# A change to a kernel

A Trainium2 kernel in Tile. Each change is traced through the code before it is run; then its result is given, and at the end why.

## The inputs

From the reference program:

~~~python
D_MODEL = 1024
BATCH = 1
SEQ = 1024
DEPTH = 2
CTX_LEN = 256
GRID_W = 64
N_MIXERS = 2
N_ATTN_LAYERS = (DEPTH + 1) // 2
N_SSD_LAYERS = DEPTH // 2
EPS = 1e-6
ATTN_HEAD_DIM = 64
ATTN_HEADS = D_MODEL // ATTN_HEAD_DIM
ATTN_KV_HEADS = 4
ATTN_GROUP = ATTN_HEADS // ATTN_KV_HEADS
ATTN_WIDTH = ATTN_HEADS * ATTN_HEAD_DIM
ATTN_KV_WIDTH = ATTN_KV_HEADS * ATTN_HEAD_DIM
ATTN_IN = 2 * ATTN_WIDTH + 2 * ATTN_KV_WIDTH
WINDOW = 128
BLOCK = 128
ROPE_BASE = 10000.0
SSD_WIDTH = 2 * D_MODEL
SSD_HEAD_DIM = 64
SSD_HEADS = SSD_WIDTH // SSD_HEAD_DIM
SSD_GROUPS = 8
SSD_HEADS_PER_GROUP = SSD_HEADS // SSD_GROUPS
SSD_STATE = 128
SSD_CONV = 5
SSD_CHUNK = 128
SSD_CONV_DIM = SSD_WIDTH + 2 * SSD_GROUPS * SSD_STATE
SSD_IN = SSD_WIDTH + SSD_CONV_DIM + 2 * SSD_HEADS
kernel_name = "hybrid_swa_ssd_diffusion_prefix"
_drawn_inputs = setup_inputs
def setup_inputs(seed: int = 0) -> dict:
    key = jax.random.key(seed)
    ks = jax.random.split(key, 20)
    f32 = jnp.float32
    nrm = lambda k, shape, s: jax.random.normal(k, shape, f32) * s
    dt0 = jnp.exp(jax.random.uniform(ks[12], (N_SSD_LAYERS, 2, SSD_HEADS), f32,
                                     math.log(1e-3), math.log(1e-1)))
    return {
        'x': nrm(ks[0], (BATCH, SEQ, D_MODEL), 1.0),
        'c': nrm(ks[1], (BATCH, D_MODEL), 1.0),
        'ctx': nrm(ks[2], (BATCH, CTX_LEN, D_MODEL), 1.0),
        'c_ctx': nrm(ks[3], (D_MODEL,), 1.0),
        'w_ada': nrm(ks[4], (DEPTH, D_MODEL, 3 * D_MODEL), 0.5 * D_MODEL ** -0.5),
        'b_ada': nrm(ks[5], (DEPTH, 3 * D_MODEL), 0.02),
        'attn_w_in': nrm(ks[6], (N_ATTN_LAYERS, D_MODEL, ATTN_IN), D_MODEL ** -0.5),
        'attn_sink': nrm(ks[7], (N_ATTN_LAYERS, ATTN_HEADS), 0.5),
        'attn_w_out': nrm(ks[8], (N_ATTN_LAYERS, ATTN_WIDTH, D_MODEL), ATTN_WIDTH ** -0.5),
        'ssd_w_in': nrm(ks[9], (N_SSD_LAYERS, D_MODEL, SSD_IN), D_MODEL ** -0.5),
        'ssd_conv_w': nrm(ks[10], (N_SSD_LAYERS, SSD_CONV, SSD_CONV_DIM), SSD_CONV ** -0.5),
        'ssd_conv_b': nrm(ks[11], (N_SSD_LAYERS, SSD_CONV_DIM), 0.02),
        'ssd_dt_bias': dt0 + jnp.log(-jnp.expm1(-dt0)),
        'ssd_a_log': jnp.log(jax.random.uniform(ks[13], (N_SSD_LAYERS, 2, SSD_HEADS), f32, 1.0, 16.0)),
        'ssd_d': 1.0 + nrm(ks[14], (N_SSD_LAYERS, SSD_HEADS), 0.1),
        'ssd_norm_w': 1.0 + nrm(ks[15], (N_SSD_LAYERS, SSD_WIDTH), 0.1),
        'ssd_w_out': nrm(ks[16], (N_SSD_LAYERS, SSD_WIDTH, D_MODEL), SSD_WIDTH ** -0.5),
        'final_norm_w': 1.0 + nrm(ks[17], (D_MODEL,), 0.1),
    }
def setup_inputs(seed=0):
    import zlib
    import numpy as np
    out = dict(_drawn_inputs(seed))
    spreads = {}
    factors = {'ctx': 3.868, 'attn_sink': 8.0, 'ssd_conv_b': 6.717, 'ssd_d': 4.949}
    for name, (base, spread) in spreads.items():
        noise = np.random.default_rng([zlib.crc32(name.encode()), seed]).standard_normal(out[name].shape)
        drawn = base * np.exp(spread * noise) if base else spread * noise
        out[name] = __import__('jax').numpy.asarray(drawn.astype(out[name].dtype))
    for name, factor in factors.items():
        out[name] = (out[name] * factor).astype(out[name].dtype)
    return out
~~~

## The kernel

This version passes the check below. Parts that the changes do not touch are left out, as marked.

~~~python
from collections import deque
from contextlib import ExitStack
import concourse.bass as bass
import concourse.tile as tile
from concourse import mybir
from concourse._compat import with_exitstack
from concourse.masks import make_identity
F32 = mybir.dt.float32
BF16 = mybir.dt.bfloat16
F32R = mybir.dt.float32r
AF = mybir.ActivationFunctionType
ALU = mybir.AluOpType
PSUM = bass.MemoryType.PSUM
DRAM = bass.MemoryType.DRAM
P = 128
D = 1024
KT = D // P
LAT = 1024
CTX = 256
EPS = 1e-6
# ... lines 21 to 27 left out
G = 8
R = 4
HP = 64
NST = 128
NCH = LAT // P
NCC = CTX // P
SW = 2048
BUFS = dict(
    wr=2, wh=2, wl=2, arow=1, rr512=2, sqt=3, ut=3, ar=3, ah=2, al=2,
# ... lines 37 to 43 stand in the diff
AHEAD = 1
PACE = 4
PARTS = 8
SLACK = (0, 0, 0)
# ... lines 48 to 59 stand in the diff
        self.q, self.late, self.now, self.lag = deque(), deque(), 0.0, 0.0
    def extend(self, steps):
        self.q.extend(steps)
    append = lambda self, step: self.q.append(step)
    def pop(self):
        if not self.q:
            self.late.popleft()[1]()
            return
        f = self.q.popleft()
        if isinstance(f, tuple):
            self.late.extend((self.now + f[0], x) for x in f[1])
        else:
            f()
    def run(self, cost):
        self.now += cost
        self.lag += cost
        while self.lag >= POST and self.q:
            self.pop()
# ... lines 78 to 80 left out
    def drain(self, n):
        while n and (self.q or self.late):
            self.pop()
# ... lines 84 to 86 left out
class Kernel:
# ... lines 88 to 91 left out
    def pool(self, name, bufs=1, space=None, ctx=None, side=None):
# ... lines 93 to 98 left out
    def t(self, pool, shape, dt, tag, bufs=None):
        self.n += 1
        kw = {"bufs": bufs or BUFS.get(tag, 1)}
        return pool.tile(shape, dt, tag=tag, name=f"{tag}_{self.n}", **kw)
# ... lines 103 to 107 left out
        self.dr = self.pool("dram", space=DRAM)
        cp = self.cp
        self.ident = t(cp, [P, P], F32, "ident")
        make_identity(nc, self.ident)
        self.ones = t(cp, [P, P], F32, "ones")
# ... lines 113 to 115 left out
        self.mhalf = t(cp, [P, 4], F32, "mhalf")
# ... lines 117 to 131 left out
    def load_cond(self, p):
# ... lines 133 to 136 left out
        nc.scalar.activation(th, cc, AF.Tanh, scale=0.5)
        nc.vector.tensor_scalar_mul(cc, cc, 0.5)
        cs = self.csf = t(cp, [P, KT, 2], F32, "cs")
        nc.vector.scalar_tensor_tensor(cs, in0=th, scalar=1.0, in1=cc, op0=ALU.add, op1=ALU.mult)
# ... lines 141 to 145 left out
    def adaln_cols(self, blocks, pool, ps):
        nc, t = self.nc, self.t
        st = {}
# ... lines 149 to 156 left out
                    nc.tensor.matmul(st["ps"][32 * j : 32 * j + 32], self.cs[:, k, :], st[j], start=k == 0, stop=k == KT - 1)
        def fin():
            row = t(self.pq, [P, 512], F32, "qf")
# ... lines 160 to 178 left out
    def load_w(self, src, kt=KT, cols=P, eng=None, pool=None):
# ... lines 180 to 182 left out
    def mm3(self, ps, pairs, first=True, last=True):
# ... lines 184 to 190 left out
    def load_halves(self, src, eng=None):
        return [self.load_w(src[:, e * 512 : (e + 1) * 512], 4, eng=eng) for e in range(2)]
    def proj_h(self, pspool, ws, rH, rL, i, tag="pj", m=P):
        out = []
        for _ in self.proj_g(out, pspool, ws, rH, rL, i, tag, m):
            pass
        return out[0]
    def proj_g(self, out, pspool, ws, rH, rL, i, tag="pj", m=P, parts=1):
        n = TT[i][1]
        e = KT // len(ws)
        ps = self.t(pspool, [P, 1024 if tag == "S" else 512], F32, tag)
# ... lines 202 to 209 left out
        ps = self.t(pspool, [P, 512], F32, "pj")
# ... lines 211 to 215 left out
    def sumsq(self, pool, parts, n):
        nc = self.nc
        acc = self.t(pool, [P, n], F32, "sqa")
# ... lines 219 to 227 left out
        self.uH[i] = self.t(self.up, [P, KT, TT[i][1]], F32R, f"uH{i}")
        self.uL[i] = self.t(self.up, [P, KT, TT[i][1]], F32R, f"uL{i}")
    def modulate(self, layer, h, r, i, k, pool=False):
# ... lines 231 to 233 left out
        sc, sh = m[:, 8 + k, c : c + 1], m[:, k, c : c + 1]
# ... lines 235 to 253 left out
        self.uH, self.uL = [None] * 3, [None] * 3
        cw = ExitStack()
        wvp = self.pool("wv", ctx=cw)
        self.cs = t(wvp, [P, KT, 32], F32, "cs32")
# ... lines 258 to 285 left out
    def rstd_c(self, pool, acc, n, width, size=512, rout=None, dout=None):
        nc, t, ps = self.nc, self.t, self.psA
# ... lines 288 to 291 left out
    def rstd_n(self, pool, pn, n, width, size=512, rout=None, dout=None):
        nc, t, ps = self.nc, self.t, self.psA
# ... lines 294 to 297 left out
        dg = t(*(dout or (pool, [P, 512], F32, "sqt"))).rearrange("p (b n) -> p b n", b=4)[:, :nb]
        nc.vector.tensor_tensor(dg, self.ident.unsqueeze(1).broadcast_to([P, nb, P]), rc.unsqueeze(2).broadcast_to([P, nb, P]), op=ALU.mult)
# ... lines 300 to 304 left out
    def norm0(self, c0, p):
        nc, t, a = self.nc, self.t, self.a
        ps, u, m = self.psA, self.up, self.mod[0]
# ... lines 308 to 337 left out
        st = {}
        def strips(k):
# ... lines 340 to 343 left out
            row = t(p1, [P, 2 * P], F32, "arow", 2)
            nc.scalar.copy(row, st[k][:, : 2 * P])
            st[k] = st[k], row
        def sums(k):
            x, row = st.pop(k)
# ... lines 349 to 351 left out
        def spread(i, rc, n):
            nb = n // P
            nc.gpsimd.tensor_tensor(rc[:, :nb], rc[:, :nb], self.mhalf[:, :nb], op=ALU.pow)
            dg = t(p1, [P, 512], F32, "sqt", 2).rearrange("p (b n) -> p b n", b=4)[:, :nb]
# ... lines 356 to 367 left out
        acc = t(p1, [P, 512], F32, "sqa", 1)
        nc.scalar.activation(acc, hs[0][0], AF.Square)
        for k in range(1, KT):
            sq = t(p1, [P, 512], F32, "sqt", 2)
# ... lines 372 to 385 left out
        pj = [t(ps, [P, 512], F32, "pj") for _ in range(G0)]
# ... lines 387 to 456 left out
        nc.vector.stream_shuffle(b, ps, mask=[(j + 16) % 32 for j in range(32)])
# ... lines 458 to 498 left out
    def qkvg(self, p, wk, wvp):
        nc, t, a = self.nc, self.t, self.a
        ps = self.psA
# ... lines 502 to 536 left out
        def fill(m):
            for f in ada[:m]:
                f()
            del ada[:m]
# ... lines 541 to 554 left out
        ps = self.psA
# ... lines 556 to 594 left out
    def att_back(self, p, st, oH, oL, tick):
        nc, t = self.nc, self.t
        ps = self.psA
        j, b, i, o, kb, sms, sg, rs = st
        pv = t(ps, [P, 512], F32, "pv")
        for x, bb in enumerate(kb):
            pt = t(ps, [P, R, P], F32, "pt")
# ... lines 602 to 612 left out
        pt = t(ps, [P, 512], F32, "pt")
# ... lines 614 to 625 left out
    def attention(self, c0, ckv):
        nc, t, a = self.nc, self.t, self.a
        ps = self.psA
# ... lines 629 to 645 left out
        def out_steps(i):
# ... lines 647 to 656 left out
            def one(m):
# ... lines 658 to 675 left out
                else:
                    sq = t(p, [P, n], F32, "ut")
# ... lines 678 to 681 left out
                        nc.gpsimd.tensor_tensor(st["acc"], st["acc"], sq, op=ALU.add)
            def rstd_last(p):
# ... lines 684 to 690 left out
                dg = t(p, [P, n], F32, "ut").rearrange("p (b n) -> p b n", b=4)
# ... lines 692 to 711 left out
        fill = {2: pr[:QC], 0: pr[QC:], 1: out_steps(2) + out_steps(0)}
# ... lines 713 to 719 left out
        def tick(flush=False):
            nonlocal cur, nxt
            seen[i] += 1
            while done[i] < (total[i] if flush else min(total[i], -(-total[i] * seen[i] // count[i]))):
                with self.tc.high_priority(offset=-300), self.tc.issue_after(self.last[max(-len(self.last), -PACE)]):
                    if cur is None:
# ... lines 726 to 729 left out
                        src = next((fill[y] for y in (2, 0, 1)[(2, 0, 1).index(i) :] if fill[y]), None)
# ... lines 731 to 757 left out
        with ExitStack() as c1:
# ... lines 759 to 764 left out
            for n, x in enumerate(steps[:-1]):
                if n + ahead < len(steps) - 1:
                    next(steps[n + ahead])
                for _ in x:
                    pass
            self.dt_context()
            for _ in steps[-1]:
                pass
        BUFS.update(wr=2, wh=2, wl=2)
        if "u1" in self.dump:
            for i, (s, n) in enumerate(TT):
                self.dump_split("u1", self.uH[i], self.uL[i], i, n, s)
# ... lines 777 to 779 left out
    def ssd_consts(self, p):
        nc, t, a = self.nc, self.t, self.a
        ps = self.psA
        NT = NCH + NCC
# ... lines 784 to 786 left out
        self.cb = t(p, [P, 32], F32, "cb")
        nc.sync.dma_start(self.cb, a["conv_b"])
        nc.vector.tensor_scalar_mul(self.cb, self.cb, 0.5)
        self.nw = t(p, [P, 16], F32, "nw")
# ... lines 791 to 799 stand in the diff
        self.vo = t(p, [P, NCH, 32], F32, "vo")
        self.eal = t(p, [P, 64, NT], F32, "eal")
        self.before = t(p, [P, P], mybir.dt.int32, "before")
        nc.vector.memset(self.before, 1)
        nc.gpsimd.affine_select(out=self.before, in_=self.before, pattern=[[-1, P]], compare_op=ALU.is_gt, fill=0, base=0, channel_multiplier=1)
    def dt_setup(self):
# ... lines 806 to 811 stand in the diff
        h, l = [t(q, [P, KT, 64], F32R, x) for x in ("wdth", "wdtl")]
        nc.scalar.copy(h, wr)
        nc.vector.tensor_sub(l, wr, h)
        self.wdt = h, l
# ... lines 816 to 825 left out
        nc.scalar.copy(w["h"], raw)
        nc.vector.tensor_sub(w["l"], raw, w["h"])
    def dt_part(self, pj, tokens, n, lo):
        for k in range(KT):
            for y, (w, u) in enumerate(((0, self.uH), (0, self.uL), (1, self.uH))):
                self.nc.tensor.matmul(pj[:64, :n], self.wdt[w][:, k, :], tokens(u, k), start=k + y == 0, stop=k == KT - 1 and y == 2)
                yield n * N512 / 512
    def dt_quad(self, pj, d, f, n, lo):
        row = 64 * d + 32 * f
        return self.nc.scalar.activation(self.dts[row : row + 32, lo : lo + n], pj[32 * d : 32 * d + 32, :n], AF.Identity, bias=self.db[row : row + 32])
    def dt_context(self):
        pj = self.t(self.psA, [P, 512], F32, "pt")
        for _ in self.dt_part(pj, lambda u, k: u[2][:, k, :], CTX, 512):
# ... lines 839 to 848 left out
    def dt_chain(self):
# ... lines 850 to 855 left out
        nc.scalar.activation(w4, w1, AF.Tanh, scale=-0.5)
# ... lines 857 to 868 left out
        nc.vector.scalar_tensor_tensor(dt, in0=dt, scalar=0.0, in1=w1, op0=ALU.max, op1=ALU.add)
        ln, da, acs = w2, w1, w3
        nc.vector.tensor_scalar_max(ln, dt, 1.0e-38)
        nc.scalar.activation(ln, ln, AF.Ln)
        nc.vector.tensor_scalar(out=da, in0=dt, scalar1=self.al, scalar2=None, op0=ALU.mult)
        nc.vector.tensor_tensor_scan(out=acs[:64], data0=keep[:64], data1=da[:64], initial=0.0, op0=ALU.mult, op1=ALU.add)
        nc.vector.tensor_tensor_scan(out=acs[64:, ::-1], data0=keep[64:, ::-1], data1=da[64:, ::-1], initial=0.0, op0=ALU.mult, op1=ALU.add)
        av = acs.rearrange("p (c n) -> p c n", n=P)
# ... lines 877 to 879 left out
        for d in range(2):
            for f in range(2):
                nc.sync.dma_start(self.acs_d[0][32 * d : 32 * d + 32, 512 * f : 512 * f + 512], acs[64 * d + 32 * f : 64 * d + 32 * f + 32, :512])
        nc.vector.tensor_sub(ln, ln, acs)
        dd = w1
        nc.vector.tensor_sub(dd.rearrange("p (c n) -> p c n", n=P), tot.unsqueeze(2).broadcast_to([P, 5, P]), av)
        nc.scalar.activation(et, tot, AF.Exp)
        for d in range(2):
            for f in range(2):
                row = slice(64 * d + 32 * f, 64 * d + 32 * f + 32)
                nc.sync.dma_start(self.eal_d[0][32 * d : 32 * d + 32, 4 * f : 4 * f + 4], et[row, :4])
                nc.sync.dma_start(self.eal_d[0][32 * d : 32 * d + 32, 8 + f : 9 + f], et[row, 4:])
# ... lines 892 to 913 stand in the diff
        nc = self.nc
        steps = [lambda: nc.scalar.activation(acc[:, lo:hi], raw[:, lo:hi], AF.Identity, scale=self.cw[:, x, 2:3], bias=self.cb[:, x : x + 1])]
        def tap(j):
            a, b = max(lo, 2 - j), min(hi, n + 2 - j)
            nc.vector.scalar_tensor_tensor(acc[:, a:b], in0=raw[:, a + j - 2 : b + j - 2], scalar=self.cw[:, x, j : j + 1], in1=acc[:, a:b], op0=ALU.mult, op1=ALU.add)
        return steps + [lambda j=j: tap(j) for j in (0, 1, 3, 4)]
    def silu(self, raw, acc):
        nc = self.nc
        return [lambda: nc.scalar.activation(raw, acc, AF.Tanh),
                lambda: nc.vector.scalar_tensor_tensor(acc, in0=raw, scalar=1.0, in1=acc, op0=ALU.add, op1=ALU.mult)]
    def front(self, g, st, post, first=None):
        nc, t, a = self.nc, self.t, self.a
        ps, p, pf = self.psA, self.ps_, self.pf
        uH, uL = self.uH, self.uL
        def weights(src, kt, cols):
            w = {}
            raw = t(self.wp, [P, kt, cols], F32, "wr")
            nc.sync.dma_start(raw, src.rearrange("p (k c) -> p k c", k=kt))
            def high():
                w["h"] = t(self.wp, [P, kt, cols], F32R, "wh")
                nc.scalar.copy(w["h"], raw)
            def low():
                w["l"] = t(self.wp, [P, kt, cols], F32R, "wl")
                nc.vector.tensor_sub(w["l"], raw, w["h"])
            w["steps"] = [high, low]
            return w
        def need(w):
            while "l" not in w:
                post.pop()
# ... lines 943 to 949 stand in the diff
                for x in range(lo, hi):
                    nc.tensor.transpose(raw[:, x * P : (x + 1) * P], acc[:, x * P : (x + 1) * P], self.ident)
            def ev(d, lo, hi):
                nc.scalar.copy(d[:, :, o : o + P], raw[:, lo * P : hi * P].rearrange("p (c n) -> p c n", n=P))
            for d, lo, hi in dst:
                steps.append(lambda lo=lo, hi=hi: tr(lo, hi))
                steps.append(lambda d=d, lo=lo, hi=hi: ev(d, lo, hi))
            return [(LATE, steps)]
        tiles = [(16 + g, "bT"), (2 * g, 0), (2 * g + 1, 1), (24 + g, "cT")]
        st["xn"] = [t(p, [P, 4, R * HP], F32, "xn4") for _ in range(2)] + [t(p, [P, NCC, R * HP], F32, "xn2")]
        st["bn"] = [t(p, [P, 4, NST], F32, "bn4") for _ in range(2)] + [t(p, [P, NCC, NST], F32, "bn2")]
        st["sz"] = []
        loads = [wx(x) for x, _ in tiles] + [wz(0), wz(1)]
        w = first or loads[0]()
        if first is None:
            post.extend(w["steps"])
        skip = 0
        if g == 0:
            skip = 2
            ws = [w, loads[1]()]
            post.extend(ws[1]["steps"])
            raws = [t(ps, [P, LAT], F32, "pj2") for _ in range(2)]
            accs = [t(p, [P, LAT], F32, "bT"), t(pf, [P, LAT], F32, "cacc")]
            def products(dst, w, r, cost):
                for k in range(KT):
                    for y, (l, u) in enumerate(((w["h"], uH), (w["h"], uL), (w["l"], uH))):
# ... lines 976 to 994 left out
        for n, (x, kind) in list(enumerate(tiles))[skip:]:
            need(w)
            cur, w = w, loads[n + 1]()
            nat = {"bT": ("bn", 0), 0: ("xn", 0), 1: ("xn", P)}.get(kind)
            wh, wl = cur["h"], cur["l"]
            if nat:
                raw = t(ps, [P, 512], F32, "psD")[:, :CTX]
                for k in range(KT):
                    for y, (l, r) in enumerate(((wh, uH), (wh, uL), (wl, uH))):
                        nc.tensor.matmul(raw, l[:, k, :], r[2][:, k, :], start=k + y == 0, stop=k == KT - 1 and y == 2)
                        yield N256
                acc = t(pf, [P, CTX], F32, "cctx")
                post.extend(self.taps(x, raw, acc, 0, CTX, CTX) + self.silu(raw, acc) + natural(raw, acc, [(st[nat[0]][2], 0, 2)], nat[1], 2))
            raw = t(ps, [P, LAT], F32, "pj2")
            acc = t(pf, [P, LAT], F32, "cacc") if nat and kind != "bT" else t(p, [P, LAT], F32, kind)
            for k in range(KT):
                for y, (l, r) in enumerate(((wh, uH), (wh, uL), (wl, uH))):
                    for i in range(2):
                        nc.tensor.matmul(raw[:, 512 * i : 512 * i + 512], l[:, k, :], r[i][:, k, :], start=k + y == 0, stop=k == KT - 1 and y == 2)
                        yield N512
                if k == 3:
                    post.extend(w["steps"])
            post.extend(self.taps(x, raw, acc, 0, LAT, LAT) + self.silu(raw, acc))
            if nat:
                post.extend(natural(raw, acc, [(st[nat[0]][i], 4 * i, 4 * i + 4) for i in range(2)], nat[1], 8))
            def done(kind=kind, acc=acc):
                st[kind] = acc
            post.append((LATE, [done]) if nat else done)
        need(w)
# ... lines 1024 to 1053 stand in the diff
        p = self.ps_ = self.pool("sfront", ctx=c0)
        def hd(d, g):
            return slice(32 * d + 4 * g, 32 * d + 4 * g + 4)
        def X(st, c):
            return st["xn"][c // 4][:, c % 4, :]
        def B(st, c):
            return st["bn"][c // 4][:, c % 4, :]
        def xweight(st, g, c, d):
            xw = t(ps2, [P, R, HP], F32, "xw")
            nc.gpsimd.tensor_tensor(xw, X(st, c).rearrange("p (r h) -> p r h", r=R),
                                    self.dtdec[:, c, hd(d, g)].unsqueeze(2).broadcast_to([P, R, HP]), op=ALU.mult)
            return xw
        def decay(hn, h, g, c, d):
            nc.gpsimd.tensor_tensor(hn, h, self.eal[:, hd(d, g), c].unsqueeze(2).broadcast_to([P, R, HP]), op=ALU.mult)
        def flat(x):
            return x.rearrange("p r h -> p (r h)")
        def states(g, st):
            st["hb"] = {}
            jobs = [(0, 8), (0, 9), (1, 9), (1, 8)] + [(1, c) for c in range(NCH - 1, 0, -1)]
            xw = {}
            h = None
            for n, (d, c) in enumerate(jobs):
                if n == 0:
                    xw[0] = xweight(st, g, c, d)
                    yield
                if n + 1 < len(jobs):
                    xw[n + 1] = xweight(st, g, jobs[n + 1][1], jobs[n + 1][0])
                s = t(ps, [P, 512], F32, "psD")[:, :256]
                nc.tensor.matmul(s, B(st, c), flat(xw.pop(n)), start=True, stop=True)
                sv = s.rearrange("p (r h) -> p r h", r=R)
                if n in (0, 2):
                    h = t(ps2, [P, R, HP], F32, "hx")
                    nc.scalar.copy(h, sv)
                else:
                    if n == 1:
                        hn = t(ps2, [P, R, HP], F32, "hf0")
                    else:
                        o = NCH - 1 if n == 3 else c - 1
                        hn = t(ps2, [P, R, HP], F32, f"hb{o if g % 2 == 0 else NCH - 1 - o}")
                    decay(hn, h, g, c, d)
                    nc.vector.tensor_add(hn, hn, sv)
                    if n == 1:
                        st["hf"] = hn
                    else:
                        st["hb"][o] = h = hn
                yield
        fwd, bwd = {}, {}
        def load_rows(n, d):
            if n < G * NCH:
# ... lines 1103 to 1108 stand in the diff
        def decays(n):
            g, c = divmod(n, NCH)
            x = fwd.pop(n)
            nc.vector.copy_predicated(x, self.before.unsqueeze(1).broadcast_to([P, R, P]), bwd.pop(n))
            for r in range(R):
                nc.scalar.activation(x[:, r], x[:, r], AF.Exp, bias=self.vf[:, c, 4 * g + r : 4 * g + r + 1])
            load_rows(n + 2, 1)
            return x
# ... lines 1117 to 1128 stand in the diff
                hn = t(ps2, [P, R, HP], F32, "hf")
                decay(hn, st["hf"], g, c, 0)
# ... lines 1131 to 1154 stand in the diff
            load_rows(n + 2, 0)
            nM = None
# ... lines 1157 to 1172 stand in the diff
            fill(3)
            tick()
# ... lines 1175 to 1185 stand in the diff
        st = {}
        done = 0.0
        chain = None
        work = self.front(0, st, post, {**self.first, "steps": []})
        while done < DTLATE:
            cost = next(work)
            post.run(cost)
            done += cost
        st["spread"]()
# ... lines 1195 to 1205 stand in the diff
        load_rows(1, 1)
        for cost in work:
            post.run(cost)
            done += cost
            if 1 in st and chain is None:
# ... lines 1211 to 1215 left out
        post.flush()
        for _ in chain:
            pass
        offset(0)
        M = decays(0)
        st["xw"] = xweight(st, 0, 0, 0)
        self.tail = None
        with ExitStack():
            for g in range(G):
                nst = {}
                if g < G - 1:
                    work, total = self.front(g + 1, nst, post, st.get("next")), FRONT
                else:
                    cf.close()
                    post.flush()
                    work, total = self.ssd_out(self.pool("out", ctx=c0, side="right"), [(p, [P, 2, 512], F32, "xn4")] * 4, p, ps2, post), OUT * 0.85
# ... lines 1232 to 1246 left out
                for c in range(NCH):
                    def fill(x):
                        run(total * (c + sum(SEGS[: x + 1]) / sum(SEGS)) / NCH)
                    M = slot(g * NCH + c, st, M, fill, tick, g == G - 1)
# ... lines 1251 to 1260 left out
        for _ in work:
            pass
    def ssd_out(self, p, spare, sp, sc, post):
        nc, t, a = self.nc, self.t, self.a
        ps = self.psA
# ... lines 1266 to 1269 left out
        def weights(m, k0, k1):
            w = []
            for e in range(2):
                lo, hi = max(k0, 8 * e), min(k1, 8 * e + 8)
                if lo < hi:
                    wh, wl = self.load_w(a["w_so"][m, e][:, (lo - 8 * e) * P : (hi - 8 * e) * P], hi - lo)
                    w += [(wh[:, x], wl[:, x]) for x in range(hi - lo)]
            return w
        def residual(m, s, n):
# ... lines 1279 to 1283 left out
            else:
                if m % 2 == 0:
                    pair[m] = self.h4 = t(*spare[m // 2])
                h[m] = self.h4[:, m % 2]
# ... lines 1288 to 1294 stand in the diff
                nc.scalar.activation(sq, hm, AF.Square)
                (nc.vector if dve else nc.gpsimd).tensor_tensor(self.acc, self.acc, sq, op=ALU.add)
        def tail(s, n, h, r, k, m0):
            for m in range(m0, m0 + k):
                if k > 1 and m in TAILP:
                    nc.gpsimd.tensor_tensor(h[m], h[m], r, op=ALU.mult)
                    nc.scalar.activation(h[m], h[m], AF.Copy, scale=fw[:, m : m + 1])
                else:
                    nc.vector.scalar_tensor_tensor(h[m], in0=h[m], scalar=fw[:, m : m + 1], in1=r, op0=ALU.mult, op1=ALU.mult)
            src = h[m0] if k == 1 else pair[m0][:, :, s - 512 : s - 512 + n]
            dst = a["out"][m0 * P : (m0 + k) * P, s : s + n]
            nc.sync.dma_start(dst if k == 1 else dst.rearrange("(a p) n -> p a n", p=P), src)
        sweeps = [(0, 0, range(7)), (0, 1, range(8)), (0, 0, range(7, 8)), (1, 0, range(8))]
# ... lines 1308 to 1313 stand in the diff
                dst[i, 8 * e + k] = self.oH[e][:, k, :], self.oL[e][:, k, :]
        def load():
            if len(ws) < len(pairs):
                raw = t(self.wp, [P, 2, 512], F32, "wr")
                nc.sync.dma_start(raw, a["w_sk"][pairs[len(ws)]].rearrange("p (k c) -> p k c", k=2))
                w = {}
                def high():
                    w["h"] = t(self.wp, [P, 2, 512], F32R, "wh")
                    nc.scalar.copy(w["h"], raw)
                def low():
                    w["l"] = t(self.wp, [P, 2, 512], F32R, "wl")
                    nc.vector.tensor_sub(w["l"], raw, w["h"])
                w["steps"] = [high, low]
                ws.append(w)
# ... lines 1328 to 1333 stand in the diff
            n = put[0]
# ... lines 1335 to 1344 stand in the diff
        load()
        load()
        fetch(14)
        post.extend(ws[0]["steps"])
        for _ in range(2):
            split()
        j = 0
        for n, (i, mg, qs) in enumerate(sweeps):
            if n == 3:
                alloc(1, 1)
            pj = [t(ps, [P, 2, 512], F32, "pj2") for _ in range(2)]
# ... lines 1356 to 1360 left out
            for q in qs:
                w = ws[j]
                j += 1
                while "l" not in w:
                    post.pop()
                load()
                for z in range(2):
# ... lines 1368 to 1377 left out
                    hi, lo = dst[i, k]
# ... lines 1379 to 1395 left out
        acc, hs = {}, {512: {}, 768: {}}
# ... lines 1397 to 1435 left out
def rope_tables():
    import numpy as np
    pos = np.arange(LAT)
    row, col = pos // 64, pos % 64
    half = 32
# ... lines 1441 to 1450 left out
def layout(i):
    import numpy as np
    def tiles(w, cols=P):
        k, n = w.shape
        return np.ascontiguousarray(w.reshape(k // P, P, n // cols, cols).transpose(2, 1, 0, 3)).reshape(n // cols, P, -1)
    d = {}
    d["xT"] = np.ascontiguousarray(i["x"][0].T)
    d["ctxT"] = np.ascontiguousarray(i["ctx"][0].T)
    cc = np.stack([i["c"][0], i["c_ctx"]], -1)
    d["cc"] = np.ascontiguousarray(cc.reshape(KT, P, 2).transpose(1, 0, 2)).reshape(P, -1)
    d["w_ada"] = np.ascontiguousarray(i["w_ada"].reshape(2, KT, P, 6, 512).transpose(0, 3, 1, 2, 4))
    w = i["w_ada"][0, :, : 2 * D].reshape(KT, P, 2, KT, P)
    d["w_ad0"] = np.ascontiguousarray(w.transpose(3, 1, 0, 2, 4)).reshape(KT, P, -1)
    d["xn"] = np.ascontiguousarray(i["x"][0, TT[1][0] : TT[1][0] + TT[1][1]])
    d["ctxn"] = np.ascontiguousarray(i["ctx"][0])
    d["bada"] = np.ascontiguousarray(i["b_ada"].reshape(2, 24, P).transpose(2, 0, 1)).reshape(P, 48)
    w = i["attn_w_in"][0]
    d["wq"] = tiles(w[:, :1024])
    d["wk"] = tiles(w[:, 1024:1280])
    d["wv"] = np.ascontiguousarray(w[:, 1280:1536].reshape(2, 4, P, 256).transpose(0, 2, 1, 3)).reshape(2, P, 1024)
    perm = np.concatenate([np.arange(h * HD, (h + 1) * HD) for j in range(KV) for e in range(2) for h in (4 * j + e, 4 * j + 2 + e)])
    d["wg"] = tiles(w[:, 1536:][:, perm])
    d["wg0"] = np.ascontiguousarray(d["wg"][:4].reshape(4, P, KT, P).transpose(2, 1, 0, 3)).reshape(KT, P, -1)
    d["wg1"] = np.ascontiguousarray(d["wg"][4:6].reshape(2, P, 4, 2, P).transpose(2, 1, 3, 0, 4)).reshape(4, P, -1)
    d["wo"] = tiles(i["attn_w_out"][0][perm])
    d["sink"] = np.ascontiguousarray(i["attn_sink"].reshape(1, HEADS))
    d["cos"], d["sin"] = rope_tables()
    q = np.arange(P)[:, None]
    k = np.arange(P)[None, :]
    lm = np.where(k < q, np.float32(NEG), np.float32(0))
    rm = np.where(k > q, np.float32(NEG), np.float32(0))
# ... lines 1482 to 1488 stand in the diff
    d["conv_b"] = np.ascontiguousarray(i["ssd_conv_b"][0].reshape(32, P).T)
    d["norm_w"] = np.ascontiguousarray(i["ssd_norm_w"][0].reshape(16, P).T)
    d["ssd_d"] = np.ascontiguousarray(i["ssd_d"].reshape(1, 32))
    for x, y in (("dt_bias", "ssd_dt_bias"), ("a_log", "ssd_a_log")):
        d[x] = np.repeat(i[y].reshape(2, 1, 32), 2, 1).reshape(P, 1)
    d["w_so"] = np.ascontiguousarray(i["ssd_w_out"][0].reshape(2, 8, P, 8, P).transpose(3, 0, 2, 1, 4)).reshape(8, 2, P, 1024)
    d["w_sk"] = np.ascontiguousarray(i["ssd_w_out"][0].reshape(8, 2, P, 2, 512).transpose(3, 0, 2, 1, 4)).reshape(2, 8, P, 1024)
    d["final_w"] = np.ascontiguousarray(i["final_norm_w"].reshape(KT, P).T)
    return d
def kernel(**inputs):
# ... lines 1499 to 1504 left out
    a["out"] = nc.dram_tensor("out", (D, LAT), F32, kind="ExternalOutput").ap()
# ... lines 1506 to 1508 left out
    return np.ascontiguousarray(r.results[0]["out"].T)[None]
~~~

## The check

Each version is built for the chip and then run in the instruction-level simulator with its race detector on. The run must end, and the outputs must be finite and agree with the reference within bounds. A version can fail by a data race, a semaphore race, a deadlock, NaN or inf, wrong values, a read of memory that it has not written, or a refusal by the build. The simulator fills memory that was never written with NaN and refuses most reads of bytes that still belong to an earlier tile. Tile gives a tile its slot at its first write; tiles of one tag take their slots in the order in which the code first writes them, while other ready work may be reordered; a deadlock over slots is found when the kernel is built.

## Change 1, to the kernel above

~~~diff
--- before.py
+++ after.py
@@ -37,7 +37,7 @@
     pj=1, S=2, pt=2, pv=1,
     rope_b=2, qf=3, qh=3, ql=2, kHH=2, kLL=2, qs=2, sgt=2, sm=7, mx=2, nm=2, es=2, sums=2, ph=2, pl=2, co=1, ot=2,
     oraw=3, h1=2, h1k=8, wada=8, sqa=1,
-    cacc=2, cctx=1, bT=2, cT=2, xn4=4, xn2=1, bn4=4, bn2=1, sz=2, xw=2, hf=2, hx=2, fd=2, bd=2, y2=1, xs=1, uT=2, pj2=2, psX=3, sk=2, dg=2,
+    cacc=2, cctx=1, bT=2, cT=2, xn4=4, xn2=1, bn4=4, bn2=1, sz=2, xw=2, hf=2, hx=2, fd=2, bd=2, y2=1, yt=3, eb=2, pj2=2, psX=3, sk=2, dg=2,
 )
 VLAST = 0
 G0 = 6
@@ -48,12 +48,12 @@
 QC = 5
 TAILP = (3, 7)
 N512, N256 = 0.229, 0.120
-FRONT = 4 * 48 * N512 + 3 * 24 * N256 + 8 * 24 * N256
+FRONT = 4 * 48 * N512 + 3 * 24 * N256 + 4 * 24 * N512
 OUT = 4 * 30 * 3 * N512
 POST = 0.5
 DTLATE = 40.0
 LATE = 3.0
-SEGS = (1.5, 2.0, 2.0, 2.2, 2.2)
+SEGS = (3.5, 1.8, 1.5, 1.5, 1.5)
 _STOP = None
 class Queue:
     def __init__(self):
@@ -791,9 +791,8 @@
         nc.sync.dma_start(self.nw, a["norm_w"])
         self.dsk = t(p, [P, 32], F32, "dsk")
         nc.sync.dma_start(self.dsk, a["ssd_d"].broadcast_to([P, 32]))
-        self.half = t(p, [P, 1], F32, "half")
-        nc.vector.memset(self.half, -0.5)
-        self.eacs = t(p, [P, NCH, 64], F32, "eacs")
+        self.eps4 = t(p, [P, 1], F32, "eps4")
+        nc.vector.memset(self.eps4, 4.0 * EPS)
         self.dtdec = t(p, [P, NT, 64], F32, "dtdec")
         self.dtb = t(p, [P, NCH, 32], F32, "dtb")
         self.vf = t(p, [P, NCH, 32], F32, "vf")
@@ -806,6 +805,7 @@
         nc, t, a = self.nc, self.t, self.a
         dr, q = self.dr, self.pdt
         self.acs_d = t(dr, [1, 64, LAT], F32, "acs")
+        self.eacs_d = t(dr, [2, 32, LAT], F32, "eacsd")
         self.eal_d = t(dr, [1, 64, NCH + NCC], F32, "eald")
         wr = t(q, [P, KT, 64], F32, "wdtr")
         nc.sync.dma_start(wr, a["w_dt"].rearrange("p (k c) -> p k c", k=KT))
@@ -892,22 +892,24 @@
         nc.scalar.activation(dd, dd, AF.Exp)
         nc.vector.tensor_mul(dd, dd, dt)
         nc.scalar.activation(acs, acs, AF.Exp)
+        for d in range(2):
+            for f in range(2):
+                nc.sync.dma_start(self.eacs_d[d][:, 512 * f : 512 * f + 512], acs[64 * d + 32 * f : 64 * d + 32 * f + 32, :512])
         def spread():
             ps = self.psA
             for b in range(5):
                 sl = slice(b * P, (b + 1) * P)
                 pt = t(ps, [P, 4, 2, 2, 32], F32, "psX")
-                for x, y in enumerate((dd, acs, dt, ln)[: 1 if b == 4 else 4]):
+                for x, y in enumerate((dd, dt, ln)[: 1 if b == 4 else 3]):
                     nc.tensor.transpose(pt[:, x].rearrange("p d f h -> p (d f h)"), y[:, sl], self.ident)
                 if b == 4:
                     nc.scalar.copy(self.dtdec[:, 8:10, :].rearrange("p f (d h) -> p d f h", d=2), pt[:, 0])
                 else:
                     c = slice(b, b + 5, 4)
                     nc.scalar.copy(self.dtdec[:, c, :].rearrange("p f (d h) -> p d f h", d=2), pt[:, 0])
-                    nc.scalar.copy(self.eacs[:, c, :].rearrange("p f (d h) -> p d f h", d=2), pt[:, 1])
-                    nc.scalar.copy(self.dtb[:, c, :], pt[:, 2, 1])
-                    nc.scalar.copy(self.vf[:, c, :], pt[:, 3, 0])
-                    nc.vector.tensor_sub(self.vo[:, c, :], pt[:, 3, 1], self.vf[:, c, :])
+                    nc.scalar.copy(self.dtb[:, c, :], pt[:, 1, 1])
+                    nc.scalar.copy(self.vf[:, c, :], pt[:, 2, 0])
+                    nc.vector.tensor_sub(self.vo[:, c, :], pt[:, 2, 1], self.vf[:, c, :])
             nc.sync.dma_start(self.eal, self.eal_d.broadcast_to([P, 64, NCH + NCC]))
         return spread
     def taps(self, x, raw, acc, lo, hi, n):
@@ -943,7 +945,7 @@
         def wx(x):
             return lambda: weights(a["w_x"][x], KT, P)
         def wz(q):
-            return lambda: weights(a["w_z"][g, q], 4, 256)
+            return lambda: weights(a["w_z"][2 * g + q], KT, P)
         def natural(raw, acc, dst, o, n):
             steps = []
             def tr(lo, hi):
@@ -1024,30 +1026,29 @@
         w0, w = w, loads[5]()
         post.extend(w["steps"])
         for i in range(2):
-            pj = t(ps, [P, 4, 256], F32, "pj2")
+            pj = t(ps, [P, 2, 512], F32, "pj2")
             for q in range(2):
                 ww = (w0, w)[q]
                 need(ww)
-                for c in range(4):
-                    for k in range(4):
-                        u, v = uH[i][:, 4 * q + k, c * P : (c + 1) * P], uL[i][:, 4 * q + k, c * P : (c + 1) * P]
-                        for y, (l, r) in enumerate(((u, ww["h"]), (u, ww["l"]), (v, ww["h"]))):
-                            nc.tensor.matmul(pj[:, c], l, r[:, k, :], start=c % 2 + q + k + y == 0, stop=c % 2 == 1 and q == 1 and k == 3 and y == 2)
-                            yield N256
+                for k in range(KT):
+                    for y, (l, u) in enumerate(((ww["h"], uH), (ww["h"], uL), (ww["l"], uH))):
+                        nc.tensor.matmul(pj[:, q], l[:, k, :], u[i][:, k, :], start=k + y == 0, stop=k == KT - 1 and y == 2)
+                        yield N512
                 if i == 1 and q == 0 and g + 1 < G:
                     st["next"] = weights(a["w_x"][16 + g + 1], KT, P)
                     post.extend(st["next"]["steps"])
-            sz = t(self.pz, [P, 4, 256], F32, "sz")
+            sz = t(self.pz, [P, 2, 512], F32, "sz")
             def tanh(sz=sz, pj=pj):
                 nc.scalar.activation(sz, pj, AF.Tanh, scale=0.5)
             def prod(sz=sz, pj=pj):
                 nc.vector.scalar_tensor_tensor(sz, in0=sz, scalar=1.0, in1=pj, op0=ALU.add, op1=ALU.mult)
-                st["sz"] += [sz[:, x] for x in range(4)]
+                st["sz"] += [sz[:, :, x * P : (x + 1) * P] for x in range(4)]
             post.extend([tanh, prod])
     def ssd(self, c0):
         nc, t, a = self.nc, self.t, self.a
         ps = self.psA
         self.uN_d = [t(self.dr, [2, P, P * NCH], F32, f"uN{g}") for g in range(G)]
+        self.rn_d = [[t(self.dr, [1, 512], F32, f"rn{g}_{i}") for i in range(2)] for g in range(G)]
         self.wp = self.pool("ws", ctx=c0)
         self.ssd_consts(self.pool("ssdc", ctx=c0))
         cf, pf = self.cf, self.pf
@@ -1103,6 +1104,14 @@
                 g, c = divmod(n, NCH)
                 x = (fwd, bwd)[d][n] = t(ps2, [P, R, P], F32, ("fd", "bd")[d])
                 nc.sync.dma_start(x, self.acs_d[:, hd(d, g), c * P : (c + 1) * P].broadcast_to([P, R, P]))
+        eb = {}
+        def load_scale(n):
+            if n < G * NCH:
+                g, c = divmod(n, NCH)
+                x = eb[n] = t(ps2, [P, 2, 2, P], F32, "eb")
+                for f in range(2):
+                    src = self.eacs_d[:, 4 * g + f : 4 * g + f + 3 : 2, c * P : (c + 1) * P]
+                    nc.sync.dma_start(x[64 * f : 64 * f + 64], src.unsqueeze(0).broadcast_to([64, 2, 2, P]))
         def offset(n):
             g, c = divmod(n, NCH)
             nc.gpsimd.tensor_tensor(bwd[n], bwd[n], self.vo[:, c, 4 * g : 4 * g + 4].unsqueeze(2).broadcast_to([P, R, P]), op=ALU.add)
@@ -1117,12 +1126,12 @@
         def slot(n, st, M, fill, tick, last):
             g, c = divmod(n, NCH)
             cs = slice(c * P, (c + 1) * P)
-            xc = X(st, c).rearrange("p (r h) -> p r h", r=R)
             pcb = t(ps, [P, 512], F32, "psX")[:, :P]
             nc.tensor.matmul(pcb, st["bT"][:, cs], st["cT"][:, cs], start=True, stop=True)
-            po = t(ps, [P, 512], F32, "psX")
-            nc.tensor.matmul(po[:, :256], st["cT"][:, cs], flat(st["hf"]), start=True, stop=True)
-            nc.tensor.matmul(po[:, 256:], st["cT"][:, cs], flat(st["hb"][c]), start=True, stop=True)
+            po = t(ps, [P, 2, 2, P], F32, "psX")
+            for d, h in enumerate((st["hf"], st["hb"][c])):
+                for e in range(2):
+                    nc.tensor.matmul(po[:, d, e], flat(h)[:, e * P : (e + 1) * P], st["cT"][:, cs], start=True, stop=True)
             nc.vector.tensor_tensor(M, M, pcb.unsqueeze(1).broadcast_to([P, R, P]), op=ALU.mult)
             if c < NCH - 1:
                 S = t(ps, [P, 512], F32, "psX")
@@ -1131,24 +1140,24 @@
                 nc.tensor.matmul(S[:, :256], B(st, c), flat(st["xw"]), start=True, stop=True)
                 nc.vector.tensor_add(hn, hn, S[:, :256].rearrange("p (r h) -> p r h", r=R))
                 st["hf"] = hn
-            y2 = t(ps2, [P, 2, R, HP], F32, "y2")
-            nc.vector.tensor_tensor(y2, po.rearrange("p (d r h) -> p d r h", d=2, r=R),
-                                    self.eacs[:, c, :].rearrange("p (d q) -> p d q", d=2)[:, :, 4 * g : 4 * g + 4].unsqueeze(3).broadcast_to([P, 2, R, HP]), op=ALU.mult)
-            fill(0)
-            xs = t(ps2, [P, R, HP], F32, "xs")
+            x = eb.pop(n)
+            y2 = t(ps2, [P, 2, 2, P], F32, "y2")
             dg = t(ps2, [P, 1], F32, "dg")
-            nc.vector.tensor_tensor_reduce(out=flat(xs)[:, :P], in0=pcb, in1=self.ident, scale=1.0, scalar=0.0, op0=ALU.mult, op1=ALU.add, accum_out=dg)
+            nc.vector.tensor_tensor_reduce(out=y2[:, 0, 0], in0=pcb, in1=self.ident, scale=1.0, scalar=0.0, op0=ALU.mult, op1=ALU.add, accum_out=dg)
             sk = t(ps2, [P, R], F32, "sk")
             nc.vector.scalar_tensor_tensor(sk, in0=self.dtb[:, c, 4 * g : 4 * g + 4], scalar=dg, in1=self.dsk[:, 4 * g : 4 * g + 4], op0=ALU.mult, op1=ALU.add)
-            y = ys[n % 2]
-            yf = y[:, :256]
-            yv = yf.rearrange("p (r h) -> p r h", r=R)
-            nc.gpsimd.tensor_tensor(xs, xc, sk.unsqueeze(2).broadcast_to([P, R, HP]), op=ALU.mult)
-            nc.gpsimd.tensor_tensor(yv, y2[:, 0], y2[:, 1], op=ALU.add)
-            yadd = nc.gpsimd.tensor_tensor(yv, yv, xs, op=ALU.add)
+            nc.vector.tensor_tensor(y2, po, x, op=ALU.mult)
+            xv = x.rearrange("p d e q -> p (d e) q")
+            nc.gpsimd.tensor_tensor(xv, self.ident.unsqueeze(1).broadcast_to([P, R, P]), sk.unsqueeze(2).broadcast_to([P, R, P]), op=ALU.mult)
+            nc.gpsimd.tensor_tensor(M, M, xv, op=ALU.add)
+            fill(0)
+            y = t(ps2, [P, 2, P], F32, "yt")
+            yadd = nc.gpsimd.tensor_tensor(y, y2[:, 0], y2[:, 1], op=ALU.add)
+            load_scale(n + 2)
             yd = t(ps, [P, 512], F32, "psX")
             for r in range(R):
-                nc.tensor.matmul(yd[:, r * HP : (r + 1) * HP], M[:, r], X(st, c)[:, r * HP : (r + 1) * HP], start=True, stop=True)
+                e, f = divmod(r, 2)
+                nc.tensor.matmul(yd[64 * f : 64 * f + 64, e * P : (e + 1) * P], X(st, c)[:, r * HP : (r + 1) * HP], M[:, r], start=True, stop=True)
             if self.tail is not None:
                 self.tail(t(ps, [P, 512], F32, "psX"))
             fill(1)
@@ -1157,16 +1166,15 @@
             if n + 1 < G * NCH:
                 with self.tc.issue_after(yadd.ins):
                     offset(n + 1)
-            nc.vector.tensor_add(yv, yv, yd[:, :256].rearrange("p (r h) -> p r h", r=R))
-            ymul = nc.vector.tensor_mul(yf, yf, st["sz"][c])
-            ss = t(ps2, [P, 1], F32, "ss", 2)
-            nc.scalar.activation(y2.rearrange("p d r h -> p (d r h)")[:, :257], y[:, :257], AF.Square, scale=1.0 / 16.0, accum_out=ss)
-            nc.gpsimd.tensor_tensor(ss, ss, self.half, op=ALU.pow)
+            nc.vector.tensor_add(y, y, yd[:, :256].rearrange("p (e q) -> p e q", e=2))
+            ymul = nc.vector.tensor_mul(y, y, st["sz"][c])
+            nc.sync.dma_start(self.uN_d[g][:, :, cs].rearrange("e p n -> p e n"), y)
+            nc.scalar.activation(y2[:, 0], y, AF.Square, scale=1.0 / 16.0)
+            nc.gpsimd.tensor_tensor(y2[:, 1, 0], y2[:, 0, 0], y2[:, 0, 1], op=ALU.add)
             fill(2)
             if n + 1 < G * NCH:
                 with self.tc.issue_after(ymul.ins):
                     nM = decays(n + 1)
-            nc.scalar.activation(yf, yf, AF.Copy, scale=ss)
             if c < NCH - 2:
                 st["xw"] = xweight(st, g, c + 1, 0)
             tick()
@@ -1175,11 +1183,14 @@
             fill(4)
             tick()
             def tail(pt):
-                uT = t(ps2, [P, 2, P], F32, "uT")
-                for e in range(2):
-                    nc.tensor.transpose(pt[:, e * P : (e + 1) * P], yf[:, e * P : (e + 1) * P], self.ident)
-                    nc.scalar.activation(uT[:, e], pt[:, e * P : (e + 1) * P], AF.Copy, scale=self.nw[:, 2 * g + e : 2 * g + e + 1])
-                nc.sync.dma_start(self.uN_d[g][:, :, cs].rearrange("e p n -> p e n"), uT)
+                nc.tensor.matmul(pt[:, :1], y2[:, 1, 0], self.ones[:, :1], start=True, stop=True)
+                if c % 4 == 0:
+                    self.ss = t(ps2, [P, 4], F32, "ss", 2)
+                ss = self.ss
+                nc.scalar.activation(ss[:, c % 4 : c % 4 + 1], pt[:, :1], AF.Identity, bias=self.eps4)
+                if c % 4 == 3:
+                    nc.gpsimd.tensor_tensor(ss, ss, self.mhalf, op=ALU.pow)
+                    nc.sync.dma_start(self.rn_d[g][c // 4].rearrange("o (c p) -> p (o c)", c=4), ss)
             self.tail = tail
             return nM
         post = Queue()
@@ -1195,11 +1206,8 @@
         self.cdt.close()
         self.pz = self.pool("sz", ctx=c0)
         ps2 = self.pool("scan", ctx=c0)
-        ys = []
-        for x in range(2):
-            y = t(ps2, [P, 260], F32, f"y{x}")
-            nc.vector.memset(y[:, 256:257], 16.0 * (4.0 * EPS) ** 0.5)
-            ys.append(y)
+        load_scale(0)
+        load_scale(1)
         load_rows(0, 0)
         load_rows(0, 1)
         load_rows(1, 0)
@@ -1288,7 +1296,7 @@
             nc.sync.dma_start(h[m], self.h_d[m][i][:, s - 512 * i : s - 512 * i + n])
         def square(m, s, n, hm, first, dve):
             if first:
-                self.acc = t(*{0: (sp, [P, n], F32, "xn2"), 512: (sp, [P, n], F32, "bn2"), 768: (sc, [P, n], F32, "xs")}[s])
+                self.acc = t(*{0: (sp, [P, n], F32, "xn2"), 512: (sp, [P, n], F32, "bn2"), 768: (sc, [P, n], F32, "yt")}[s])
                 nc.scalar.activation(self.acc, hm, AF.Square)
             else:
                 sq = t(sp, [P, 512], F32, "bn4")[:, :n]
@@ -1308,6 +1316,7 @@
         pairs = [(mg, q) for _, mg, qs in sweeps for q in qs]
         order = [(i, k) for i in range(2) for k in range(16)]
         ws, feats, dst, ready, put = [], [], {}, set(), [0]
+        scales = [t(sp, [P, LAT], F32, x) for x in ("bT", "cT")]
         def alloc(i, e):
             self.oH[e], self.oL[e] = [t(self.up, [P, KT, 512], F32R, f"{x}{e}") for x in ("uH", "uL")]
             for k in range(8):
@@ -1328,6 +1337,8 @@
         def fetch(n):
             while len(feats) < min(n, put[0] + 4):
                 i, k = order[len(feats)]
+                if k % 2 == 0:
+                    nc.sync.dma_start(scales[k // 2 % 2][:, :512], self.rn_d[k // 2][i].broadcast_to([P, 512]))
                 feats.append(t(p, [P, 512], F32, "oraw"))
                 nc.sync.dma_start(feats[-1], self.uN_d[k // 2][k % 2, :, 512 * i : 512 * i + 512])
         def split():
@@ -1335,10 +1346,15 @@
             if n < len(feats):
                 put[0] += 1
                 hi, lo = dst[order[n]]
+                k = order[n][1]
+                def scale():
+                    nc.gpsimd.tensor_tensor(feats[n], feats[n], scales[k // 2 % 2][:, :512], op=ALU.mult)
+                def high():
+                    nc.scalar.activation(hi, feats[n], AF.Copy, scale=self.nw[:, k : k + 1])
                 def low():
-                    nc.vector.tensor_sub(lo, feats[n], hi)
+                    nc.vector.scalar_tensor_tensor(lo, in0=feats[n], scalar=self.nw[:, k : k + 1], in1=hi, op0=ALU.mult, op1=ALU.subtract)
                     ready.add(order[n])
-                post.extend([lambda: nc.scalar.copy(hi, feats[n]), low])
+                post.extend([scale, high, low])
         self.oH, self.oL = [None] * 2, [None] * 2
         for e in range(2):
             alloc(0, e)
@@ -1482,7 +1498,7 @@
     z = np.zeros((P, P), np.float32)
     d["mask"] = np.concatenate([lm, z, rm, z, z, lm, z, z, z], 1).astype(np.float32)
     w = i["ssd_w_in"][0]
-    d["w_z"] = np.ascontiguousarray(w[:, :SW].reshape(2, 4, P, G, 256).transpose(3, 0, 2, 1, 4)).reshape(G, 2, P, 1024)
+    d["w_z"] = tiles(w[:, :SW])
     d["w_x"] = tiles(w[:, SW : SW + 4096])
     d["w_dt"] = tiles(w[:, SW + 4096 :], 64)[0]
     d["conv_w"] = np.ascontiguousarray(i["ssd_conv_w"][0].reshape(5, 32, P).transpose(2, 1, 0)).reshape(P, 160)
~~~

### Trace

**Step 1, the hunks in order.**
- BUFS: `y2=1` stays; `xs` and `uT` go; `yt=3, eb=2` arrive. FRONT and SEGS are pacing.
- `ssd_consts`: `half` and `eacs` go; `eps4` [P,1] arrives.
- `dt_setup`, `dt_chain`: new DRAM tile `eacs_d` [2,32,LAT], written by four DMAs from `acs`; `spread` transposes three rows, not four.
- `front`: z is computed feature-major. `wz` loads [P,KT,128]; `pj` and `sz` become [P,2,512].
- `ssd`: DRAM `rn_d`; new `load_scale` on tag `eb`.
- `slot`: `po` becomes [P,2,2,P], scaled by `eb`; the skip term moves into M's diagonal; `yd` is transposed; `y` has tag `yt`; `y2[:, 1, 0]` holds sums of squares.
- `tail`: a matmul over `y2[:, 1, 0]`, then `ss`, then a DMA to `rn_d`.
- `ssd_out`: `scales` on tags `bT`, `cT`; `fetch` loads `rn_d`; `split` posts `scale`, `high`, `low`.
- `layout`: `w_z` becomes `tiles(w[:, :SW])`.

**Step 2, `eacs_d` and `eb`.** Does each partition get its head's scale? `acs` row 64d+32f holds direction d and token half f, and `[:512]` goes to columns 512f. In `load_scale`, partitions 64f to 64f+63 take heads `4 * g + f : 4 * g + f + 3 : 2`. For g=7, f=1 that is 29:32:2, heads 29 and 31, in range. Partition 64f+h of block e is therefore head 4g+2e+f, and `divmod(r, 2)` places head r there. The DMAs come after `nc.scalar.activation(acs, acs, AF.Exp)`, and `load_scale(0)` follows the chain, so the bytes are written first.

**Step 3, the slots of `eb`.** Tiles 0 and 1 are loaded before the loop, and slot n loads n+2 after the last use of `x`, `nc.gpsimd.tensor_tensor(M, M, xv, op=ALU.add)`. With two slots, n+2 takes n's slot, and all of n's readers stand earlier in the code. No cycle arises here.

**Step 4, `spread`.** Rows are now dd, dt, ln at 0, 1, 2. The copies read `pt[:, 0]`, `pt[:, 1, 1]`, `pt[:, 2, 0]` and `pt[:, 2, 1]`. The indices follow the renumbering.

**Step 5, z.** `w_z[2g+q]` is [P,1024], viewed as k=8, c=128. Output `pj[:, q]` is 512 fp32, one 2 KiB bank, and its group has one start at k=y=0 and one stop at k=7, y=2. Groups q=0 and q=1 lie in different banks. `sz[:, :, x * P : (x + 1) * P]` is [P,2,128], which matches `y`.

**Step 6, products in `slot`.** `po[:, d, e]` contracts state: `flat(h)[:, e*P:...]` gives 128 features by 128 tokens. Four matmuls share a bank, each with start=True. As the Trainium skill's PSUM page says, `first_mm` clears bits and not data; nothing accumulates afterwards, so the columns survive. `yd` writes 64 partitions from 0 or 64, as single-shot groups. The diagonal: M is source by target, and `ident * sk` adds sk[t,r]·X[t], the former skip term. GpSimd's operands there are SBUF tiles, and the DVE product has one PSUM input, `po`. These are legal.

**Step 7, the norm.** `Square` with scale 1/16 gives y²/256. The Pool adds the halves and the ones-column matmul sums 128 partitions, giving a mean over 256 features per token. The bias `eps4` is 4·EPS, matching the doubled z gate. Arithmetic agrees.

**Step 8, the lifetime of `y2`.** The tag has one slot. Which accesses belong to the y2 of slot n-1, and where do they stand? Within slot n-1 it is written by `tensor_tensor_reduce(out=y2[:, 0, 0], ...)`, the `po` product, `Square` and the Pool sum. Its last reader is `nc.tensor.matmul(pt[:, :1], y2[:, 1, 0], self.ones[:, :1], ...)` inside `tail`. That closure is stored by `self.tail = tail` and called in the next slot: `if self.tail is not None: self.tail(t(ps, [P, 512], F32, "psX"))`, after the `yd` matmuls. The old `tail` read `yf`, from the alternating `ys` pair, and did not touch `y2`.

By hand:
- n=0: `self.tail = None`, so no tail runs. y2_0 takes the only slot.
- n=1: pcb_1, po_1 and S_1 take psX tiles. The DVE multiplies M by pcb and adds S to `hn`. Next comes `tensor_tensor_reduce` into y2_1, its first write. It needs y2_0's slot, so every accessor of y2_0 must have finished, the tail matmul included.

**Step 9, can that tail matmul go ahead early?** Its data is ready: y2_0[:,1,0] and `ones`. Reordering on the tensor engine would let it pass the `yd` matmuls if only data counted. It also makes the first write of a psX tile, however, and psX tiles are first written in code order: pcb_1, po_1, S_1, yd_1, tail pt. So yd_1 must be first written before pt. The `yd` matmuls read M after `tensor_tensor(M, M, xv)`; `xv` needs `sk`; `sk` needs `scalar=dg`; `dg` is the `accum_out` of the very `tensor_tensor_reduce` that waits for y2_0's slot.

The chain closes: reduce(y2_1) waits for the release of y2_0; that waits for the tail matmul; that waits for yd_1's first write; that waits for M's diagonal; that waits for reduce(y2_1).

Would another free psX slot help? There are three. S_1 frees one after the `hn` addition, but yd_1 is next for it. pcb_1 is still held, since the waiting reduce reads `in0=pcb`; po_1 is held, since the `y2` product comes later. No slot reaches the tail out of turn.

**Step 10, could something unseen break the cycle?** The printed `BUFS.update(wr=2, wh=2, wl=2)` leaves `y2` alone, and the new call `t(ps2, [P, 2, 2, P], F32, "y2")` passes no `bufs`. The tail call stands in printed lines of `slot`, and nothing else printed invokes the closure between the end of slot 0 and y2_1's write. Left-out lines 1232 to 1246 and 1251 to 1260 cannot be read.

**Step 11, other tags in `slot`.** `yt` has three slots, and its readers (the uN DMA and `Square`) lie in the same slot iteration. `ss` has two slots, one tile per four slots; `tail` uses `c % 4` from its own closure, so columns 0 to 3 are all written before the `pow`. Neither adds a cycle.

**Step 12, `ssd_out`.** `fetch` rewrites `scales[k // 2 % 2]` at k=4 while `scale` for k=0 is only posted. After two `split` calls put[0] is 2, so `fetch` may reach k=5. Whether the posted step is emitted earlier depends on left-out lines, so this stays an open possibility of wrong values. It would be met only after all the scan slots.

**Step 13, weighing.** The arithmetic, layouts and operand rules hold up. The one-slot `y2`, now read by the deferred `tail` after the next tile's first write, forms a cycle through psX order at n=1 on every schedule, and a deadlock over slots is found when the kernel is built. The `scales` doubt is uncertain and later. The forecast is a deadlock.

Verdict before the run: it deadlocks (chance of passing: 6 in 100).

### Result

The version deadlocked.

~~~text
DeadlockException: Deadlock detected!
Tile uH2_3595_16529 (needed by I-16530, InstDMACopy from kernel.py::1296) is waiting for a slot of tag 'uH2' of pool 'u' (bufs=1); all of that tag's slots are held by uH2_1717_6977.
Tile uL2_3692_17039 (needed by I-17040, InstDMACopy from kernel.py::1296) is waiting for a slot of tag 'uL2' of pool 'u' (bufs=1); all of that tag's slots are held by uL2_1718_6978.
Tile eb_2309_9697 (needed by I-9698, InstDMACopy from kernel.py::1114) is waiting for a slot of tag 'eb' of pool 'scan' (bufs=2); all of that tag's slots are held by eb_2215_9153, eb_2294_9601.
Tile fd_2315_9729 (needed by I-9730, InstDMACopy from kernel.py::1106) is waiting for a slot of tag 'fd' of pool 'scan' (bufs=2); all of that tag's slots are held by fd_2218_9160, fd_2296_9617.
Tile bd_2316_9754 (needed by I-9755, InstDMACopy from kernel.py::1106) is waiting for a slot of tag 'bd' of pool 'scan' (bufs=2); all of that tag's slots are held by bd_2273_9529, bd_2297_9639.
Tile y2_2305_9673 (needed by I-9675, InstCustomDveAnt from kernel.py::1146) is waiting for a slot of tag 'y2' of pool 'scan' (bufs=1); all of that tag's slots are held by y2_2279_9546.
Tile xw_2355_10014 (needed by I-10015, InstTensorTensor from kernel.py::1064) is waiting for a slot of tag 'xw' of pool 'scan' (bufs=2); all of that tag's slots are held by xw_2317_9756, xw_2336_9878.
Tile sz_2425_10375 (needed by I-10378, InstActivation from kernel.py::1042) is waiting for a slot of tag 'sz' of pool 'sz' (bufs=2); all of that tag's slots are held by sz_2265_9457, sz_2272_9520.
Tile pj2_2476_10577 (needed by I-10579, InstMatmult from kernel.py::1015) is waiting for a slot of tag 'pj2' of pool 'psB' (bufs=2); all of that tag's slots are held by pj2_2395_10230, pj2_2426_10376.
Tile wh_2518_10841 (needed by I-10842, InstTensorCopy from kernel.py::936) is waiting for a slot of tag 'wh' of pool 'ws' (bufs=2); all of that tag's slots are held by wh_2443_10449, wh_2485_10646.
[cut]
~~~

## Trying a fix

Steps 8 and 9 found it: y2_2305, wanted at line 1146, waits for y2_2279 in a `bufs=1` tag. The change made deferred `tail` read `y2[:, 1, 0]`. A `yt` tile must carry that sum instead, needing no space. Step 12's reused `scales` outlive likewise; `fetch` needs fresh tiles.

~~~diff
--- before.py
+++ after.py
@@ -1171,5 +1171,6 @@
             nc.sync.dma_start(self.uN_d[g][:, :, cs].rearrange("e p n -> p e n"), y)
             nc.scalar.activation(y2[:, 0], y, AF.Square, scale=1.0 / 16.0)
-            nc.gpsimd.tensor_tensor(y2[:, 1, 0], y2[:, 0, 0], y2[:, 0, 1], op=ALU.add)
+            sq = t(ps2, [P, P], F32, "yt")
+            nc.gpsimd.tensor_tensor(sq, y2[:, 0, 0], y2[:, 0, 1], op=ALU.add)
             fill(2)
             if n + 1 < G * NCH:
@@ -1184,5 +1185,5 @@
             tick()
             def tail(pt):
-                nc.tensor.matmul(pt[:, :1], y2[:, 1, 0], self.ones[:, :1], start=True, stop=True)
+                nc.tensor.matmul(pt[:, :1], sq, self.ones[:, :1], start=True, stop=True)
                 if c % 4 == 0:
                     self.ss = t(ps2, [P, 4], F32, "ss", 2)
@@ -1317,5 +1318,5 @@
         order = [(i, k) for i in range(2) for k in range(16)]
         ws, feats, dst, ready, put = [], [], {}, set(), [0]
-        scales = [t(sp, [P, LAT], F32, x) for x in ("bT", "cT")]
+        scales = {}
         def alloc(i, e):
             self.oH[e], self.oL[e] = [t(self.up, [P, KT, 512], F32R, f"{x}{e}") for x in ("uH", "uL")]
@@ -1339,5 +1340,6 @@
                 i, k = order[len(feats)]
                 if k % 2 == 0:
-                    nc.sync.dma_start(scales[k // 2 % 2][:, :512], self.rn_d[k // 2][i].broadcast_to([P, 512]))
+                    scales[i, k // 2] = t(sp, [P, LAT], F32, ("bT", "cT")[k // 2 % 2])
+                    nc.sync.dma_start(scales[i, k // 2][:, :512], self.rn_d[k // 2][i].broadcast_to([P, 512]))
                 feats.append(t(p, [P, 512], F32, "oraw"))
                 nc.sync.dma_start(feats[-1], self.uN_d[k // 2][k % 2, :, 512 * i : 512 * i + 512])
@@ -1348,6 +1350,7 @@
                 hi, lo = dst[order[n]]
                 k = order[n][1]
+                rs = scales[order[n][0], k // 2]
                 def scale():
-                    nc.gpsimd.tensor_tensor(feats[n], feats[n], scales[k // 2 % 2][:, :512], op=ALU.mult)
+                    nc.gpsimd.tensor_tensor(feats[n], feats[n], rs[:, :512], op=ALU.mult)
                 def high():
                     nc.scalar.activation(hi, feats[n], AF.Copy, scale=self.nw[:, k : k + 1])
~~~

The accessors of `y2` now end inside their own slot. Three `yt` slots hold the pending sum, the previous `y` and the next one; the pending sum is released by a tail that does not need the new `y`, so no cycle forms. Fresh scale tiles keep each posted multiply on its own pair's values. The footprint is unchanged. The left-out calls around `ssd_out` and the last tail remain the main risk. Chance of passing: 77 in 100.

The patched version was refused by the build.

~~~text
ValueError: Unable to balance aps with more than 3 dims for APs eb_2214_9150 and eacsd_2053_8272 with shapes [64, 4, 1, 128] and [64, 2, 2, 128]; aps [[512, 64], [128, 4], [1, 1], [1, 128]] and [[0, 64], [32768, 2], [2048, 2], [1, 128]]
  Generated at kernel.py:1114
  line 1525, in kernel: with tile.TileContext(nc, schedule_with_timeline_sim=True) as tc:
~~~

### A second try, on top of the first

The first patch got past the slot deadlock; the build now reaches a refusal that the deadlock had hidden. The message names line 1114, the `dma_start` of `load_scale`, and tile eb_2214. Its source walks four dimensions: 64 broadcast partitions at step 0, 2 directions at step 32768, 2 heads at step 2048, and 128 tokens at step 1. Directions and heads cannot merge, since 2 times 2048 is 4096 and not 32768, so the pair exceeds 3 dimensions. The change brought this load in; step 2 checked its heads but not its dimensions. A repair has to keep each transfer within three. One DMA per direction does so: 64, 2, 128 on both sides. The other new printed transfers, to `uN_d`, `rn_d` and `eacs_d` and from `rn_d`, need at most three.

~~~diff
--- before.py
+++ after.py
@@ -1111,6 +1111,7 @@
                 x = eb[n] = t(ps2, [P, 2, 2, P], F32, "eb")
                 for f in range(2):
-                    src = self.eacs_d[:, 4 * g + f : 4 * g + f + 3 : 2, c * P : (c + 1) * P]
-                    nc.sync.dma_start(x[64 * f : 64 * f + 64], src.unsqueeze(0).broadcast_to([64, 2, 2, P]))
+                    for d in range(2):
+                        src = self.eacs_d[d][4 * g + f : 4 * g + f + 3 : 2, c * P : (c + 1) * P]
+                        nc.sync.dma_start(x[64 * f : 64 * f + 64, d], src.unsqueeze(0).broadcast_to([64, 2, P]))
         def offset(n):
             g, c = divmod(n, NCH)
~~~

Each load now has a source of 64 by 2 by 128 and a destination of the same shape, so balancing stays within three dimensions. Four DMAs fill each `eb` tile: two partition halves by two directions, covering it whole with the same heads as before. Slot order is untouched. The remaining risk is a later refusal or wrong values in the new normalisation path, which no run has yet reached. Chance of passing: 80 in 100.

The patched version passed the check.

The run confirms that the build, the race detector and the values accept both patches together; the patched version was not run on a chip. The patch cures both faults for the check. The `eb` load gives up one DMA for two. The first try guessed at left-out calls: "`fetch` needs fresh tiles" is at most likely, and no run tested that hunk alone. The first try says that a `yt` tile must carry the sum; a separate small tag would also break the cycle, if there is room for it.

## Why change 1 failed

Two rules decide it: a slot passes on only after every accessor of its tile, and, as stated with the check, tiles of one tag are first written in code order. Before the change `tail` read `yf` from the alternating `ys` pair, every `y2` access lay inside its own slot, and `yd` read `M` without the skip term. The printed part of the message shows the wait for `y2` but not the `psX` leg; that leg follows from the second rule and the printed lines, in which the `psX` tile `yd` is first written before the tile that `tail` writes.

The second fault has a rule of its own, which the build's refusal shows: the two sides of one DMA must balance within three dimensions. The `src` of `load_scale` had four that cannot merge. The kernel before the change had no such load, since `eacs` was filled on chip by copies in `spread`.

On a chip. The build stops while the instructions are being ordered, so no program exists and nothing reaches a chip.

The trace in hindsight. Steps 8 and 9 decided it, and they hold. Step 10 could not read the left-out lines; the result settles that nothing there breaks the cycle.

Step 12 says the `scales` doubt would be met only after all the scan slots. That is false: `ssd_out` is the `work` of the last group (`g == G - 1`), which `fill` runs inside that group's slots. This does not touch the deadlock at n=1.

Step 13 says "The arithmetic, layouts and operand rules hold up", but the build later refused the `load_scale` DMA, whose head order step 2 had checked and whose dimensions no step counted.

Step 12's doubt itself stays untested, and it rests on left-out calls of `fetch`. The patched version takes a new tile for each pair, so a later load cannot replace a row that a posted `scale` still reads.

To carry over. When a change makes a deferred closure read a tile, check whether that read stands in the code after the first write of the tile that will take its slot (with one slot, the next tile of the tag), and follow every tag whose first writes the closure must queue behind back to that write. Count the dimensions of each new DMA on both sides as well, because a deadlock can hide that refusal.
